# SBUF layout split over several pools with padded matmul operand tiles, a bfloat16 scratch for the squares, and a new matmul order in the second feed-forward block

A Trainium2 kernel in Tile, reviewed for correctness before it was run.

## The reference

~~~python
import jax, jax.numpy as jnp
from jax import lax
import numpy as np
D_MODEL = 2048
BATCH = 1
SEQ = 256
DEPTH = 1
HEAD_DIM = 64
MOBA_HEADS = 8
MOBA_BLOCK = 256
MOBA_TOPK = 3
MOBA_QCHUNK = 32
SB_HEADS = 8
SB_QBLOCK = 128
SWA_HEADS = 8
SWA_KV_HEADS = 2
SWA_WINDOW = 128
CONV_CH = 512
CONV_K = 3
D_FF = 5632
N_BRANCH = 4
EPS = 1e-6
MOBA_W = MOBA_HEADS * HEAD_DIM
SB_W = SB_HEADS * HEAD_DIM
SWA_QW = SWA_HEADS * HEAD_DIM
SWA_KVW = SWA_KV_HEADS * HEAD_DIM
BRANCH_W = 512
GATE_W = N_BRANCH * D_MODEL
IN_COLS = 3 * MOBA_W + 3 * SB_W + SWA_QW + 2 * SWA_KVW + 3 * CONV_CH + GATE_W
kernel_name = "hybrid_parallel_moba_stickbreak_swa_conv_macaron"
def _in_proj_splits():
    widths = [MOBA_W, MOBA_W, MOBA_W, SB_W, SB_W, SB_W, SWA_QW, SWA_KVW, SWA_KVW,
              CONV_CH, CONV_CH, CONV_CH]
    return [int(v) for v in np.cumsum(widths)]
def rms_norm(x, g):
    xf = x.astype(jnp.float32)
    y = xf * lax.rsqrt(jnp.mean(xf * xf, axis=-1, keepdims=True) + EPS)
    return (y * g.astype(jnp.float32)).astype(x.dtype)
def swiglu(x, w1, w3, w2):
    return (jax.nn.silu(x @ w1) * (x @ w3)) @ w2
def alibi_slopes(n):
    return 2.0 ** (-8.0 * jnp.arange(1, n + 1, dtype=jnp.float32) / n)
def moba_attention(q, k, v, slopes):
    bsz, seq, nh, dh = q.shape
    L = MOBA_BLOCK
    nb = -(-seq // L)
    pad = nb * L - seq
    n_sel = min(MOBA_TOPK, nb)
    qcl = MOBA_QCHUNK
    n_chunks = seq // qcl
    scale = dh ** -0.5
    q = q.transpose(0, 2, 1, 3)
    k = jnp.pad(k.transpose(0, 2, 1, 3), ((0, 0), (0, 0), (0, pad), (0, 0)))
    v = jnp.pad(v.transpose(0, 2, 1, 3), ((0, 0), (0, 0), (0, pad), (0, 0)))
    k_blocks = k.reshape(bsz, nh, nb, L, dh)
    v_blocks = v.reshape(bsz, nh, nb, L, dh)
    k_mean = jnp.mean(k_blocks.astype(jnp.float32), axis=3)
    gate = jnp.einsum('bhsd,bhnd->bhsn', q.astype(jnp.float32), k_mean)
    q_block = jnp.arange(seq) // L
    fully_past = jnp.arange(nb)[None, :] < q_block[:, None]
    gate = jnp.where(fully_past, gate, -jnp.inf)
    _, sel = lax.top_k(gate, n_sel)
    q_chunks = q.reshape(bsz, nh, n_chunks, qcl, dh).transpose(2, 0, 1, 3, 4)
    sel_chunks = sel.reshape(bsz, nh, n_chunks, qcl, n_sel).transpose(2, 0, 1, 3, 4)
    gather_blocks = jax.vmap(jax.vmap(lambda blocks, idx: blocks[idx]))
    def attend_chunk(args):
        c, q_c, sel_c = args
        t = c * qcl + jnp.arange(qcl)
        own = (c * qcl) // L
        k_own = lax.dynamic_slice_in_dim(k, own * L, L, axis=2)
        v_own = lax.dynamic_slice_in_dim(v, own * L, L, axis=2)
        d_own = t[:, None] - (own * L + jnp.arange(L))[None, :]
        lg_own = (jnp.einsum('bhqd,bhkd->bhqk', q_c, k_own,
                             preferred_element_type=jnp.float32) * scale
                  - slopes[:, None, None] * d_own)
        lg_own = jnp.where(d_own >= 0, lg_own, -jnp.inf)
        k_sel = gather_blocks(k_blocks, sel_c)
        v_sel = gather_blocks(v_blocks, sel_c)
        d_sel = t[:, None, None] - (sel_c[..., None] * L + jnp.arange(L))
        lg_sel = (jnp.einsum('bhqd,bhqrkd->bhqrk', q_c, k_sel,
                             preferred_element_type=jnp.float32) * scale
                  - slopes[:, None, None, None] * d_sel)
        keep = jnp.arange(n_sel) < own
        lg_sel = jnp.where(keep[:, None], lg_sel, -jnp.inf).reshape(bsz, nh, qcl, n_sel * L)
        p = jax.nn.softmax(jnp.concatenate([lg_sel, lg_own], axis=-1), axis=-1).astype(v.dtype)
        p_sel = p[..., :n_sel * L].reshape(bsz, nh, qcl, n_sel, L)
        p_own = p[..., n_sel * L:]
        return (jnp.einsum('bhqrk,bhqrkd->bhqd', p_sel, v_sel)
                + jnp.einsum('bhqk,bhkd->bhqd', p_own, v_own))
    out = lax.map(attend_chunk, (jnp.arange(n_chunks), q_chunks, sel_chunks))
    return out.transpose(1, 0, 3, 2, 4).reshape(bsz, seq, nh * dh)
def stick_breaking_attention(q, k, v):
    bsz, seq, nh, dh = q.shape
    scale = dh ** -0.5
    q = q.transpose(0, 2, 1, 3)
    k = k.transpose(0, 2, 1, 3)
    v = v.transpose(0, 2, 1, 3)
    outs = []
    for qb in range(seq // SB_QBLOCK):
        t0 = qb * SB_QBLOCK
        kl = t0 + SB_QBLOCK
        z = jnp.einsum('bhqd,bhkd->bhqk', q[:, :, t0:kl], k[:, :, :kl],
                       preferred_element_type=jnp.float32) * scale
        t = t0 + jnp.arange(SB_QBLOCK)
        causal = jnp.arange(kl)[None, :] < t[:, None]
        log_1m_beta = jnp.where(causal, jax.nn.log_sigmoid(-z), 0.0)
        after = lax.cumsum(log_1m_beta, axis=3, reverse=True) - log_1m_beta
        a = jnp.where(causal, jnp.exp(jax.nn.log_sigmoid(z) + after), 0.0)
        outs.append(jnp.einsum('bhqk,bhkd->bhqd', a.astype(v.dtype), v[:, :, :kl]))
    o = jnp.concatenate(outs, axis=2)
    return o.transpose(0, 2, 1, 3).reshape(bsz, seq, nh * dh)
def sliding_window_gqa(q, k, v, sinks, slopes):
    bsz, seq, nq, dh = q.shape
    nkv = k.shape[2]
    grp = nq // nkv
    W = SWA_WINDOW
    nblk = seq // W
    scale = dh ** -0.5
    qb = q.reshape(bsz, nblk, W, nkv, grp, dh)
    def with_prev(x):
        xb = x.reshape(bsz, nblk, W, nkv, dh)
        prev = jnp.pad(xb, ((0, 0), (1, 0), (0, 0), (0, 0), (0, 0)))[:, :-1]
        return jnp.concatenate([prev, xb], axis=2)
    kb = with_prev(k)
    vb = with_prev(v)
    dist = jnp.arange(W)[:, None] + W - jnp.arange(2 * W)[None, :]
    key_pos = (jnp.arange(nblk)[:, None] - 1) * W + jnp.arange(2 * W)[None, :]
    valid = (dist >= 0)[None] & (dist < W)[None] & (key_pos >= 0)[:, None, :]
    slope = slopes.reshape(nkv, grp)[None, None, :, :, None, None]
    logits = (jnp.einsum('bnqhgd,bnkhd->bnhgqk', qb, kb,
                         preferred_element_type=jnp.float32) * scale - slope * dist)
    logits = jnp.where(valid[None, :, None, None], logits, -jnp.inf)
    sink = sinks.astype(jnp.float32).reshape(nkv, grp)[None, None, :, :, None, None]
    m = jnp.maximum(jnp.max(logits, axis=-1, keepdims=True), sink)
    e = jnp.exp(logits - m)
    p = e / (jnp.sum(e, axis=-1, keepdims=True) + jnp.exp(sink - m))
    out = jnp.einsum('bnhgqk,bnkhd->bnqhgd', p.astype(v.dtype), vb)
    return out.reshape(bsz, seq, nq * dh)
def short_gated_conv(b_gate, c_gate, h, conv_w):
    u = c_gate * h
    y = lax.conv_general_dilated(u, conv_w, window_strides=(1,),
                                 padding=((CONV_K - 1, 0),),
                                 dimension_numbers=('NWC', 'WIO', 'NWC'),
                                 feature_group_count=u.shape[-1])
    return b_gate * y
def hybrid_mixer(xn, w_in, conv_w, sinks, w_branch, w_out):
    bsz, seq, _ = xn.shape
    proj = xn @ w_in
    (qa, ka, va, qb, kb, vb, qc, kc, vc, bg, cg, hd, gates) = jnp.split(
        proj, _in_proj_splits(), axis=-1)
    def heads(t, n):
        return t.reshape(bsz, seq, n, HEAD_DIM)
    slopes = alibi_slopes(SWA_HEADS + MOBA_HEADS)
    swa_slopes = slopes[:SWA_HEADS]
    moba_slopes = slopes[SWA_HEADS:]
    y_a = moba_attention(heads(qa, MOBA_HEADS), heads(ka, MOBA_HEADS),
                         heads(va, MOBA_HEADS), moba_slopes)
    y_b = stick_breaking_attention(heads(qb, SB_HEADS), heads(kb, SB_HEADS),
                                   heads(vb, SB_HEADS))
    y_c = sliding_window_gqa(heads(qc, SWA_HEADS), heads(kc, SWA_KV_HEADS),
                             heads(vc, SWA_KV_HEADS), sinks, swa_slopes)
    y_d = short_gated_conv(bg, cg, hd, conv_w)
    g = gates.reshape(bsz, seq, N_BRANCH, D_MODEL)
    branches = (y_a, y_b, y_c, y_d)
    merged = jax.nn.sigmoid(g[:, :, 0]) * (branches[0] @ w_branch[0])
    for n in range(1, N_BRANCH):
        merged = merged + jax.nn.sigmoid(g[:, :, n]) * (branches[n] @ w_branch[n])
    return merged @ w_out
def setup_inputs(seed: int = 0) -> dict:
    key = jax.random.key(seed)
    ks = jax.random.split(key, 16)
    def nrm(k, shape, scale):
        return jax.random.normal(k, shape, jnp.float32) * scale
    def gain(k, shape):
        return 1.0 + 0.02 * jax.random.normal(k, shape, jnp.float32)
    return {
        "x": nrm(ks[0], (BATCH, SEQ, D_MODEL), 1.0),
        "ffn1_norm": gain(ks[1], (DEPTH, D_MODEL)),
        "ffn1_w1": nrm(ks[2], (DEPTH, D_MODEL, D_FF), D_MODEL ** -0.5),
        "ffn1_w3": nrm(ks[3], (DEPTH, D_MODEL, D_FF), D_MODEL ** -0.5),
        "ffn1_w2": nrm(ks[4], (DEPTH, D_FF, D_MODEL), D_FF ** -0.5),
        "mix_norm": gain(ks[5], (DEPTH, D_MODEL)),
        "w_in": nrm(ks[6], (DEPTH, D_MODEL, IN_COLS), D_MODEL ** -0.5),
        "conv_w": nrm(ks[7], (DEPTH, CONV_K, 1, CONV_CH), CONV_K ** -0.5),
        "attn_sinks": nrm(ks[8], (DEPTH, SWA_HEADS), 1.0),
        "w_branch": nrm(ks[9], (DEPTH, N_BRANCH, BRANCH_W, D_MODEL), BRANCH_W ** -0.5),
        "w_out": nrm(ks[10], (DEPTH, D_MODEL, D_MODEL), D_MODEL ** -0.5),
        "ffn2_norm": gain(ks[11], (DEPTH, D_MODEL)),
        "ffn2_w1": nrm(ks[12], (DEPTH, D_MODEL, D_FF), D_MODEL ** -0.5),
        "ffn2_w3": nrm(ks[13], (DEPTH, D_MODEL, D_FF), D_MODEL ** -0.5),
        "ffn2_w2": nrm(ks[14], (DEPTH, D_FF, D_MODEL), D_FF ** -0.5),
        "final_norm": gain(ks[15], (D_MODEL,)),
    }
def reference(x, ffn1_norm, ffn1_w1, ffn1_w3, ffn1_w2, mix_norm, w_in, conv_w,
              attn_sinks, w_branch, w_out, ffn2_norm, ffn2_w1, ffn2_w3, ffn2_w2,
              final_norm):
    h = x
    for l in range(DEPTH):
        h = h + 0.5 * swiglu(rms_norm(h, ffn1_norm[l]), ffn1_w1[l], ffn1_w3[l], ffn1_w2[l])
        h = h + hybrid_mixer(rms_norm(h, mix_norm[l]), w_in[l], conv_w[l],
                             attn_sinks[l], w_branch[l], w_out[l])
        h = h + 0.5 * swiglu(rms_norm(h, ffn2_norm[l]), ffn2_w1[l], ffn2_w3[l], ffn2_w2[l])
    return rms_norm(h, final_norm)
_drawn_inputs = setup_inputs
def setup_inputs(seed=0):
    import zlib
    import numpy as np
    out = dict(_drawn_inputs(seed))
    spreads = {}
    factors = {'ffn1_norm': 5.253,
     'mix_norm': 2.99,
     'ffn2_norm': 21.617,
     'final_norm': 20.821,
     'attn_sinks': 52.614}
    for name, (base, spread) in spreads.items():
        noise = np.random.default_rng([zlib.crc32(name.encode()), seed]).standard_normal(out[name].shape)
        drawn = base * np.exp(spread * noise) if base else spread * noise
        out[name] = __import__('jax').numpy.asarray(drawn.astype(out[name].dtype))
    for name, factor in factors.items():
        out[name] = (out[name] * factor).astype(out[name].dtype)
    return out
~~~

## The kernel before

This version passed the check below.

~~~python
from contextlib import ExitStack
import concourse.bass as bass
import concourse.tile as tile
from concourse import mybir
from concourse.masks import make_identity
from concourse._compat import with_exitstack
F32 = mybir.dt.float32
F32R = mybir.dt.float32r
AF = mybir.ActivationFunctionType
OP = mybir.AluOpType
AX = mybir.AxisListType
P = 128
D = 2048
S = 256
NT = S // P
DFF = 5632
NK = D // P
NF = DFF // P
NQ = 512
KB = 2
LA = 2
HD = 64
WARM = 10
EPS = 1e-6
BIG = 1e30
QSCALE = HD ** -0.5
QA, KA, VA, QB, KBR, VB, QC = (i * 512 for i in range(7))
KC = 3584
BG, CG, HH = 3840, 4352, 4864
GATE = 5376
@with_exitstack
def hybrid_mixer_kernel(
    ctx: ExitStack,
    tc: tile.TileContext,
    x: bass.AP,
    ffn1_norm: bass.AP,
    ffn1_w1: bass.AP,
    ffn1_w3: bass.AP,
    ffn1_w2: bass.AP,
    mix_norm: bass.AP,
    w_in: bass.AP,
    conv_w: bass.AP,
    attn_sinks: bass.AP,
    w_branch: bass.AP,
    w_out: bass.AP,
    ffn2_norm: bass.AP,
    ffn2_w1: bass.AP,
    ffn2_w3: bass.AP,
    ffn2_w2: bass.AP,
    final_norm: bass.AP,
    out: bass.AP,
):
    nc = tc.nc
    sb = ctx.enter_context(tc.tile_pool(name="sb", bufs=1))
    ps = ctx.enter_context(tc.tile_pool(name="ps", bufs=4, space=bass.MemoryType.PSUM))
    ctx.enter_context(tc.manual_schedule())
    ident = sb.tile([P, P], F32, name="ident")
    make_identity(nc, ident)
    gain = sb.tile([NK, P], F32, name="gain")
    nc.sync.dma_start(gain, ffn1_norm[0].rearrange("(k p) -> k p", p=P))
    vecs = sb.tile([44, P], F32, name="vecs")
    sinks = sb.tile([P, 8], F32, name="sinks")
    vt = sb.tile([P, 60], F32, name="vt")
    gains = [vt[:, i * NK:(i + 1) * NK] for i in range(3)]
    taps = vt[:, 48:60]
    xr = {(t, c): sb.tile([P, NQ], F32, name=f"x{t}_{c}") for c in range(4) for t in range(NT)}
    def load_vectors():
        for i, g in enumerate((mix_norm, ffn2_norm)):
            nc.scalar.dma_start(vecs[i * NK:(i + 1) * NK, :], g[0].rearrange("(k p) -> k p", p=P))
        nc.scalar.dma_start(vecs[32:44, :], conv_w[0, :, 0, :].rearrange("j (k p) -> (j k) p", p=P))
        nc.scalar.dma_start(sinks, bass.AP(tensor=attn_sinks.tensor, offset=attn_sinks.offset,
                                           ap=[[0, P], [1, 8]]))
    def columns(dst, src, n):
        tp = ps.tile([P, NQ], F32, name="wk")
        nc.tensor.transpose(tp[:, :n], src, ident[:n, :n])
        nc.vector.tensor_copy(dst, tp[:, :n])
    dist_a = sb.tile([P, 384], F32, name="dist_a")
    dist_c = sb.tile([P, 384], F32, name="dist_c")
    strict = sb.tile([P, P], F32, name="strict")
    uneg = sb.tile([P, P], F32, name="uneg")
    nones = sb.tile([P, P], F32, name="nones")
    mhalf = sb.tile([P, 2], F32, name="mhalf")
    def constants():
        nc.gpsimd.memset(mhalf, -0.5)
        nc.gpsimd.iota(dist_a[:, :P], pattern=[[-1, P]], base=0, channel_multiplier=1,
                       allow_small_or_imprecise_dtypes=True)
        nc.gpsimd.iota(dist_a[:, P:], pattern=[[-1, S]], base=P, channel_multiplier=1,
                       allow_small_or_imprecise_dtypes=True)
        for lo, n, b in ((0, P, 0), (P, S, P)):
            nc.gpsimd.affine_select(out=dist_a[:, lo:lo + n], in_=dist_a[:, lo:lo + n],
                                    pattern=[[-1, n]], compare_op=OP.is_ge, fill=BIG, base=b,
                                    channel_multiplier=1)
        nc.gpsimd.tensor_copy(dist_c, dist_a)
        nc.gpsimd.affine_select(out=dist_c[:, P:2 * P], in_=dist_a[:, P:2 * P], pattern=[[1, P]],
                                compare_op=OP.is_gt, fill=BIG, base=0, channel_multiplier=-1)
        nc.gpsimd.memset(nones, -1.0)
        nc.gpsimd.memset(strict, 1.0)
        nc.gpsimd.affine_select(out=strict, in_=strict, pattern=[[1, P]], compare_op=OP.is_gt,
                                fill=0.0, base=0, channel_multiplier=-1)
        nc.gpsimd.affine_select(out=uneg, in_=nones, pattern=[[-1, P]], compare_op=OP.is_gt,
                                fill=0.0, base=0, channel_multiplier=1)
    blocks = []
    after = {}
    chains = []
    posts = {}
    class Group:
        def __init__(self, w, row0, nk, col0, n, stat, done):
            self.n, self.nk, self.stat, self.done = n, nk, stat, done
            self.ps = None
            for k0 in range(0, nk, KB):
                ap = w[row0 + k0 * P:row0 + (k0 + KB) * P, col0:col0 + n]
                blocks.append([self, k0, ap.rearrange("(k p) n -> p k n", p=P), None, None])
    raws = {}
    def load(i):
        if i < 8 and i % 2 == 0:
            for t in range(NT):
                c = i // 2
                nc.sync.dma_start(xr[t, c], x[0, t * P:(t + 1) * P, c * NQ:(c + 1) * NQ])
        if i < len(blocks):
            g, k0, ap = blocks[i][:3]
            raws[i] = sb.tile([P, KB, NQ], F32, name="raw", bufs=6)
            if i == 0:
                for k in range(KB):
                    nc.sync.dma_start(raws[i][:, k, :g.n], ap[:, k])
            else:
                nc.sync.dma_start(raws[i][:, :, :g.n], ap)
    def split(i):
        if i < len(blocks):
            n = blocks[i][0].n
            raw = raws.pop(i)[:, :, :n]
            left = len(blocks) - i
            if LA < left <= n_last:
                hi = [sb.tile([P, NT, S], F32R, name="xhi", bufs=8) for _ in range(KB)]
                lo = [sb.tile([P, NT, S], F32R, name="xlo", bufs=8) for _ in range(KB)]
                hi = [h.rearrange("p t s -> p (t s)") for h in hi]
                lo = [h.rearrange("p t s -> p (t s)") for h in lo]
                pieces = [(h, l, raw[:, k]) for k, (h, l) in enumerate(zip(hi, lo))]
            else:
                hi = sb.tile([P, KB, NQ], F32R, name="whi", bufs=LA + 1)[:, :, :n]
                lo = sb.tile([P, KB, NQ], F32R, name="wlo", bufs=LA + 1)[:, :, :n]
                pieces = [(hi, lo, raw)]
                if i == 0:
                    pieces = [(hi[:, k], lo[:, k], raw[:, k]) for k in range(KB)]
                hi, lo = ([a[:, k] for k in range(KB)] for a in (hi, lo))
            for h, l, r in pieces:
                nc.scalar.copy(h, r)
                nc.vector.tensor_sub(l, r, h.bitcast(F32))
            blocks[i][3:] = [hi, lo]
    def multiply(i, tiles=range(NT)):
        g, k0, _, hi, lo = blocks[i]
        if g.ps is None:
            g.ps = [ps.tile([P, NQ], F32, name="acc") for _ in range(NT)]
        for k in range(k0, k0 + KB):
            for t in tiles:
                sh, sl = g.stat(k, t)
                o = g.ps[t][:, :g.n]
                wh, wl = hi[k - k0], lo[k - k0]
                nc.tensor.matmul(o, sl, wh, start=(k == 0), stop=False)
                nc.tensor.matmul(o, sh, wl, start=False, stop=False)
                nc.tensor.matmul(o, sh, wh, start=False, stop=(k == g.nk - 1))
        return k0 + KB == g.nk
    now = [0]
    def later(d, f, *a):
        posts.setdefault(now[0] + d, []).append((f, a))
    def run_chains():
        for ch in chains[:2]:
            if ch[1] <= now[0]:
                try:
                    gap = next(ch[0])
                    ch[1] = now[0] + gap
                except StopIteration:
                    chains.remove(ch)
                return
    def split_to(hi, lo, src, scale=None):
        if scale is None:
            nc.scalar.copy(hi, src)
            nc.vector.tensor_sub(lo, src, hi.bitcast(F32))
        else:
            nc.scalar.activation(hi, src, AF.Copy, scale=scale)
            nc.vector.scalar_tensor_tensor(lo, src, scale, hi.bitcast(F32), op0=OP.mult,
                                           op1=OP.subtract)
    class Norm:
        def __init__(self, i):
            self.i = i
            self.ss = sb.tile([P, NT, 4], F32, name=f"ss{i}")
            self.r = sb.tile([P, NT], F32, name=f"rstd{i}")
            self.hi, self.lo = {}, {}
        def squares(self, c, tiles=range(NT)):
            for t in tiles:
                junk = sb.tile([P, NQ], F32, name="junk")
                nc.scalar.activation(junk, xr[t, c], AF.Square, accum_out=self.ss[:, t, c:c + 1])
        def rstd(self, t0=0, t1=NT):
            ts = slice(t0, t1)
            v = sb.tile([P, t1 - t0], F32, name=f"var{self.i}_{t0}")
            nc.vector.tensor_reduce(v, self.ss[:, ts], axis=AX.X, op=OP.add)
            nc.vector.tensor_scalar(v, v, 1.0 / D, EPS, op0=OP.mult, op1=OP.add)
            r = self.r[:, ts]
            nc.gpsimd.tensor_tensor(r, v, mhalf[:, ts], op=OP.pow)
            e = sb.tile([P, t1 - t0], F32, name=f"err{self.i}_{t0}")
            nc.vector.tensor_mul(e, r, r)
            nc.vector.tensor_mul(e, e, v)
            nc.vector.tensor_scalar(e, e, -0.5, 1.5, op0=OP.mult, op1=OP.add)
            nc.vector.tensor_mul(r, r, e)
        def transposed(self, c, halves=(0, 1)):
            for j in halves:
                tp = ps.tile([P, 2, S], F32, name="wk")
                for k in range(2):
                    for t in range(NT):
                        o = (2 * j + k) * P
                        nc.tensor.transpose(tp[:, k, t * P:(t + 1) * P], xr[t, c][:, o:o + P], ident)
                hi = sb.tile([P, 2, S], F32R, name="xhi", bufs=8)
                lo = sb.tile([P, 2, S], F32R, name="xlo", bufs=8)
                for k in range(2):
                    kt = 4 * c + 2 * j + k
                    split_to(hi[:, k], lo[:, k], tp[:, k], gains[self.i][:, kt:kt + 1])
                    self.hi[kt], self.lo[kt] = hi[:, k], lo[:, k]
        def stat(self, k, t):
            s = slice(t * P, (t + 1) * P)
            return self.hi[k][:, s], self.lo[k][:, s]
    class Parts:
        def __init__(self):
            self.hi, self.lo = {}, {}
        def chunk(self, c):
            if c not in self.hi:
                self.hi[c] = sb.tile([P, 4, S], F32R, name="hhi", bufs=5)
                self.lo[c] = sb.tile([P, 4, S], F32R, name="hlo", bufs=5)
            return self.hi[c], self.lo[c]
        def fill(self, c, src):
            hi, lo = self.chunk(c)
            for j in range(2):
                tp = ps.tile([P, 2, S], F32, name="wk")
                for k in range(2):
                    for t in range(NT):
                        o = (2 * j + k) * P
                        nc.tensor.transpose(tp[:, k, t * P:(t + 1) * P], src[t][:, o:o + P], ident)
                split_to(hi[:, 2 * j:2 * j + 2], lo[:, 2 * j:2 * j + 2], tp)
        def stat(self, base):
            def f(k, t):
                c, j = divmod(base + k, 4)
                s = slice(t * P, (t + 1) * P)
                return self.hi[c][:, j, s], self.lo[c][:, j, s]
            return f
    def tmp(n=NQ, name="tmp"):
        return sb.tile([P, NQ], F32, name=name, bufs=6)
    def swiglu(norm, w1, w3, w2, finish):
        for part, (c0, c1) in enumerate(((0, 4), (4, 8), (8, 11))):
            h = Parts()
            for c in range(c0, c1):
                act = {}
                def gated(p, act=act):
                    for t in range(NT):
                        sig = tmp()
                        nc.scalar.activation(sig, p[t], AF.Sigmoid, scale=norm.r[:, t:t + 1])
                        act[t] = tmp()
                        nc.vector.scalar_tensor_tensor(act[t], p[t], norm.r[:, t:t + 1], sig,
                                                       op0=OP.mult, op1=OP.mult)
                def product(p, act=act, i=c - c0, h=h):
                    hs = {}
                    for t in range(NT):
                        hs[t] = tmp()
                        nc.vector.scalar_tensor_tensor(hs[t], p[t], norm.r[:, t:t + 1], act[t],
                                                       op0=OP.mult, op1=OP.mult)
                    later(2, h.fill, i, hs)
                Group(w1[0], 0, NK, c * NQ, NQ, norm.stat, gated)
                Group(w3[0], 0, NK, c * NQ, NQ, norm.stat, product)
            for c in range(4):
                def add(p, tiles=range(NT), c=c, part=part):
                    for t in tiles:
                        nc.vector.scalar_tensor_tensor(xr[t, c], p[t], 0.5, xr[t, c], op0=OP.mult,
                                                       op1=OP.add)
                    if part == 2:
                        finish(c, tiles)
                Group(w2[0], c0 * NQ, (c1 - c0) * 4, c * NQ, NQ, h.stat(0), add)
    def next_norm(norm):
        def f(c, tiles):
            norm.squares(c)
            if c == 3:
                norm.rstd()
            later(2, norm.transposed, c)
        return f
    y = {n: Parts() for n in range(4)}
    def y_part(n):
        return y[n].chunk(0)
    def mixer(norm, finish):
        r8 = sb.tile([P, NT], F32, name="r8")
        def proj(scale, dst):
            def f(p):
                for t in range(NT):
                    o = dst(t)
                    nc.scalar.activation(o, p[t][:, :o.shape[-1]], AF.Copy, scale=scale[:, t:t + 1])
            return f
        def tposed(dst, src, blks):
            for j in range(0, blks, 2):
                n = min(2, blks - j)
                tp = ps.tile([P, 2, S], F32, name="wk")
                for k in range(n):
                    for t in range(NT):
                        o = (j + k) * P
                        nc.tensor.transpose(tp[:, k, t * P:(t + 1) * P], src[t][:, o:o + P], ident)
                nc.vector.tensor_copy(dst[:, j:j + n], tp[:, :n])
        def to_heads(col, scale, name, n=NQ):
            box = []
            def f(p):
                st = {}
                for t in range(NT):
                    st[t] = tmp()
                    nc.scalar.activation(st[t], p[t], AF.Copy, scale=scale[:, t:t + 1])
                box.append(sb.tile([P, 4, S], F32, name=name, bufs=2 if name == "q" else 1))
                later(2, tposed, box[0], st, 4)
            Group(w_in[0], 0, NK, col, NQ, norm.stat, f)
            return box
        def values(col, then):
            def f(p):
                dst = sb.tile([P, NT, NQ], F32, name="v")
                for t in range(NT):
                    nc.vector.tensor_scalar_mul(dst[:, t], p[t], norm.r[:, t:t + 1])
                then(dst)
            Group(w_in[0], 0, NK, col, NQ, norm.stat, f)
        def at(*shape):
            return sb.tile([P, *shape], F32, name="at", bufs=5)
        def start(g):
            chains.append([g, now[0] + 2])
        cv = {}
        def conv_in(key):
            def f(p):
                cv[key] = {}
                for t in range(NT):
                    cv[key][t] = tmp()
                    if key != "u":
                        nc.scalar.activation(cv[key][t], p[t], AF.Copy, scale=norm.r[:, t:t + 1])
                    else:
                        nc.vector.scalar_tensor_tensor(cv[key][t], p[t], norm.r[:, t:t + 1],
                                                       cv["c"][t], op0=OP.mult, op1=OP.mult)
                if key == "u":
                    for j in range(2):
                        start(conv(j))
            return f
        def conv(j):
            hi, lo = y_part(3)
            ut = at(2, S + 2)
            nc.vector.memset(ut[:, :, :2], 0.0)
            tp = ps.tile([P, 2, S], F32, name="wk")
            tb = ps.tile([P, 2, S], F32, name="wk")
            for k in range(2):
                for t in range(NT):
                    o = (2 * j + k) * P
                    nc.tensor.transpose(tp[:, k, t * P:(t + 1) * P], cv["u"][t][:, o:o + P], ident)
                    nc.tensor.transpose(tb[:, k, t * P:(t + 1) * P], cv["b"][t][:, o:o + P], ident)
            nc.scalar.copy(ut[:, :, 2:], tp)
            o = at(2, S)
            for k in range(2):
                b = 2 * j + k
                nc.vector.tensor_scalar_mul(o[:, k], ut[:, k, 2:], taps[:, 8 + b:9 + b])
                for i in (1, 0):
                    nc.vector.scalar_tensor_tensor(o[:, k], ut[:, k, i:i + S],
                                                   taps[:, 4 * i + b:4 * i + b + 1], o[:, k],
                                                   op0=OP.mult, op1=OP.add)
            nc.vector.tensor_mul(o, o, tb)
            split_to(hi[:, 2 * j:2 * j + 2], lo[:, 2 * j:2 * j + 2], o)
            yield 1
        def weighted(n, pair, pT, v, heads):
            hi, lo = y_part(n)
            o = ps.tile([P, NQ], F32, name="wk")
            for h in range(2):
                rows, cols = slice(h * HD, (h + 1) * HD), slice(heads[h] * HD, (heads[h] + 1) * HD)
                nc.tensor.matmul(o[rows, :S], v[:, 0, cols], pT[:, h, :S], start=True, stop=False)
                nc.tensor.matmul(o[rows, P:S], v[:, 1, cols], pT[:, h, S:], start=False, stop=True)
            split_to(hi[:, pair], lo[:, pair], o[:, :S])
        def softmax(n, pair, qT, kT, v, dist, slopes, sink, vheads):
            lg = at(2, 384)
            sc = [ps.tile([P, NQ], F32, name="wk") for _ in range(2)]
            for h in range(2):
                q = qT[h * HD:(h + 1) * HD, pair, :]
                k = kT[h * HD:(h + 1) * HD]
                nc.tensor.matmul(sc[h][:, :P], q[:, :P], k[:, :P], start=True, stop=True)
                nc.tensor.matmul(sc[h][:, P:384], q[:, P:], k, start=True, stop=True)
            for h in range(2):
                nc.vector.scalar_tensor_tensor(lg[:, h], dist, -slopes[2 * pair + h],
                                               sc[h][:, :384], op0=OP.mult, op1=OP.add)
            yield 1
            st = sb.tile([P, 4, 2, 2], F32, name="st", bufs=3)
            m, l = st[:, 0], st[:, 1]
            nc.vector.tensor_reduce(m[:, 0], lg[:, :, :P], axis=AX.X, op=OP.max)
            nc.vector.tensor_reduce(m[:, 1], lg[:, :, P:], axis=AX.X, op=OP.max)
            if sink is not None:
                sk = sink[:, None, 2 * pair:2 * pair + 2].to_broadcast([P, 2, 2])
                nc.vector.tensor_max(m, m, sk)
            nc.vector.tensor_scalar_mul(m, m, -1.0)
            if sink is not None:
                nc.vector.tensor_tensor(st[:, 2], m, sk, op=OP.add)
            yield 1
            if sink is not None:
                nc.scalar.activation(st[:, 3], st[:, 2], AF.Exp)
            for h in range(2):
                for t, a, b in ((0, 0, P), (1, P, 384)):
                    nc.scalar.activation(lg[:, h, a:b], lg[:, h, a:b], AF.Exp,
                                         bias=m[:, t, h:h + 1], accum_out=l[:, t, h:h + 1])
            yield 1
            if sink is not None:
                nc.vector.tensor_add(l, l, st[:, 3])
            nc.vector.reciprocal(l, l)
            for h in range(2):
                for t, a, b in ((0, 0, P), (1, P, 384)):
                    nc.vector.tensor_scalar_mul(lg[:, h, a:b], lg[:, h, a:b], l[:, t, h:h + 1])
            yield 1
            pT = at(2, 384)
            for h in range(2):
                tp = ps.tile([P, NQ], F32, name="wk")
                for i in range(3):
                    b = slice(i * P, (i + 1) * P)
                    nc.tensor.transpose(tp[:, b], lg[:, h, b], ident)
                if h:
                    nc.vector.tensor_copy(pT[:, h], tp[:, :384])
                else:
                    nc.scalar.copy(pT[:, h], tp[:, :384])
            yield 1
            weighted(n, pair, pT, v, vheads)
            yield 1
        def sticks(n, pair, qT, kT, v):
            z = [ps.tile([P, NQ], F32, name="wk") for _ in range(2)]
            for h in range(2):
                q = qT[h * HD:(h + 1) * HD, pair, :]
                k = kT[h * HD:(h + 1) * HD]
                nc.tensor.matmul(z[h][:, :S], k[:, :P], q, start=True, stop=True)
                nc.tensor.matmul(z[h][:, S:384], k[:, P:], q[:, P:], start=True, stop=True)
            e = at(2, 384)
            for h in range(2):
                nc.scalar.activation(e[:, h], z[h][:, :384], AF.Abs)
            nc.scalar.activation(e, e, AF.Exp, scale=-1.0)
            yield 1
            nc.scalar.activation(e, e, AF.Ln, bias=1.0)
            yield 1
            def diagonal(a):
                d = a.rearrange("p h (b c) -> p h b c", c=P)[:, :, 0:3:2, :]
                nc.vector.tensor_mul(d, d, strict[:, None, None, :].to_broadcast([P, 2, 2, P]))
            sp = at(2, 384)
            for h in range(2):
                nc.vector.scalar_tensor_tensor(sp[:, h], z[h][:, :384], 0.0, e[:, h], op0=OP.max,
                                               op1=OP.add)
            diagonal(sp)
            yield 1
            ls = at(2, 384)
            for h in range(2):
                nc.vector.scalar_tensor_tensor(ls[:, h], z[h][:, :384], 0.0, e[:, h], op0=OP.min,
                                               op1=OP.subtract)
            yield 1
            af = [ps.tile([P, NQ], F32, name="wk") for _ in range(2)]
            for h in range(2):
                nc.tensor.matmul(af[h][:, :S], uneg, sp[:, h, :S], start=True, stop=False)
                nc.tensor.matmul(af[h][:, P:S], nones, sp[:, h, S:], start=False, stop=True)
                nc.tensor.matmul(af[h][:, S:384], uneg, sp[:, h, S:], start=True, stop=True)
            for h in range(2):
                nc.vector.tensor_add(ls[:, h], ls[:, h], af[h][:, :384])
            yield 1
            nc.scalar.activation(ls, ls, AF.Exp)
            yield 1
            diagonal(ls)
            yield 1
            weighted(n, pair, ls, v, (2 * pair, 2 * pair + 1))
            yield 1
        merged = {}
        mt = Parts()
        order = (3, 2, 0, 1)
        def branches(n):
            for c in range(4):
                g = {}
                def gate(p, g=g):
                    for t in range(NT):
                        g[t] = tmp()
                        nc.scalar.activation(g[t], p[t], AF.Sigmoid, scale=norm.r[:, t:t + 1])
                def branch(p, g=g, n=n, c=c):
                    for t in range(NT):
                        if n == order[0]:
                            merged[t, c] = sb.tile([P, NQ], F32, name=f"merged{t}_{c}")
                            nc.vector.tensor_mul(merged[t, c], g[t], p[t])
                        else:
                            nc.vector.tensor_mul(g[t], g[t], p[t])
                            nc.vector.tensor_add(merged[t, c], merged[t, c], g[t])
                    if n == order[-1]:
                        later(2, mt.fill, c, {t: merged[t, c] for t in range(NT)})
                Group(w_in[0], 0, NK, GATE + n * D + c * NQ, NQ, norm.stat, gate)
                Group(w_branch[0, n], 0, 4, c * NQ, NQ, y[n].stat(0), branch)
        slopes = [2.0 ** (-8.0 * i / 16) for i in range(1, 17)]
        def scaled(p):
            nc.vector.tensor_scalar_mul(r8, norm.r, QSCALE)
            conv_in("b")(p)
        Group(w_in[0], 0, NK, BG, NQ, norm.stat, scaled)
        Group(w_in[0], 0, NK, CG, NQ, norm.stat, conv_in("c"))
        Group(w_in[0], 0, NK, HH, NQ, norm.stat, conv_in("u"))
        qc = to_heads(QC, r8, "q")
        kc = sb.tile([P, 2, S], F32, name="kc")
        vc = sb.tile([P, NT, P], F32, name="vc")
        def kv_c(p):
            st = {}
            for t in range(NT):
                st[t] = tmp()
                d = st[t][:, :S].rearrange("p (h r e) -> p h r e", h=2, r=2)
                src = p[t][:, :P].rearrange("p (h e) -> p h e", h=2)
                for i in range(2):
                    nc.scalar.activation(d[:, :, i], src, AF.Copy, scale=norm.r[:, t:t + 1])
                nc.vector.tensor_scalar_mul(vc[:, t], p[t][:, P:S], norm.r[:, t:t + 1])
            later(2, tposed, kc, st, 2)
            for pair in range(4):
                chains.append([softmax(2, pair, qc[0], kc[:, pair // 2, :], vc, dist_c, slopes[:8],
                                       sinks, (pair // 2, pair // 2)), now[0] + 4])
        Group(w_in[0], 0, NK, KC, S, norm.stat, kv_c)
        qa = to_heads(QA, r8, "q")
        ka = to_heads(KA, norm.r, "k")
        def run_a(va):
            for pair in range(4):
                start(softmax(0, pair, qa[0], ka[0][:, pair, :], va, dist_a, slopes[8:], None,
                              (2 * pair, 2 * pair + 1)))
        values(VA, run_a)
        branches(order[0])
        qb = to_heads(QB, r8, "q")
        kb = to_heads(KBR, norm.r, "k")
        def run_b(vb):
            for pair in range(4):
                start(sticks(1, pair, qb[0], kb[0][:, pair, :], vb))
        values(VB, run_b)
        for n in order[1:]:
            branches(n)
        for c in range(4):
            def add(p, c=c):
                for t in range(NT):
                    nc.vector.tensor_add(xr[t, c], xr[t, c], p[t])
                finish(c, None)
            Group(w_out[0], 0, NK, c * NQ, NQ, mt.stat(0), add)
    fin = Norm(3)
    fg = {}
    def final(c, tiles):
        fin.squares(c, tiles)
        for t in tiles:
            nc.vector.tensor_mul(xr[t, c], xr[t, c], fg[c // 2][:, c % 2])
            if c == 3:
                fin.rstd(t, t + 1)
                for i in (3, 0, 1, 2):
                    if i == 2:
                        nc.scalar.activation(xr[t, i], xr[t, i], AF.Copy, scale=fin.r[:, t:t + 1])
                    else:
                        nc.vector.tensor_scalar_mul(xr[t, i], xr[t, i], fin.r[:, t:t + 1])
                    nc.sync.dma_start(out[0, t * P:(t + 1) * P, i * NQ:(i + 1) * NQ], xr[t, i])
    def load_final_gain():
        for i in range(2):
            fg[i] = sb.tile([P, 2, NQ], F32, name="q", bufs=2)
            nc.scalar.dma_start(fg[i], bass.AP(tensor=final_norm.tensor,
                                               offset=final_norm.offset + i * 2 * NQ,
                                               ap=[[0, P], [NQ, 2], [1, NQ]]))
    norms = [Norm(i) for i in range(3)]
    swiglu(norms[0], ffn1_w1, ffn1_w3, ffn1_w2, next_norm(norms[1]))
    mixer(norms[1], next_norm(norms[2]))
    n_mixer = len(blocks)
    swiglu(norms[2], ffn2_w1, ffn2_w3, ffn2_w2, final)
    n_last = blocks[-1][0].nk // KB
    for i in range(5):
        load(i)
    load_vectors()
    ready = sb.tile([P, 1], F32, name="ready")
    nc.scalar.copy(ready, ident[:, :1])
    warm = ps.tile([P, NQ], F32, name="wk")
    for _ in range(WARM):
        nc.tensor.matmul(warm[:, :P], ident, ident, start=True, stop=True)
    constants()
    columns(gains[0], gain, NK)
    for i in range(LA):
        norms[0].transposed(0, (i,))
        split(i)
    for i in range(len(blocks)):
        now[0] = i
        load(i + 5)
        split(i + LA)
        if 0 < i < 7:
            c, j = divmod(i + 1, 2)
            norms[0].transposed(c, (j,))
            if j:
                norms[0].squares(c - 1)
        if i == 7:
            norms[0].squares(3)
            norms[0].rstd()
            columns(vt[:, NK:], vecs, 44)
        g = blocks[i][0]
        if i + n_last < len(blocks):
            if multiply(i):
                g.done(g.ps)
        elif multiply(i, (0,)):
            g.done(g.ps, (0,))
            for j in range(n_last):
                multiply(i + 1 - n_last + j, (1,))
            g.done(g.ps, (1,))
        for f, a in posts.pop(i, []):
            f(*a)
        run_chains()
        if i == n_mixer + 40:
            load_final_gain()
    assert not posts and not chains
_INS = ["x", "ffn1_norm", "ffn1_w1", "ffn1_w3", "ffn1_w2", "mix_norm", "w_in", "conv_w",
        "attn_sinks", "w_branch", "w_out", "ffn2_norm", "ffn2_w1", "ffn2_w3", "ffn2_w2",
        "final_norm"]
_OUTS = [((1, 256, 2048), "float32")]
def kernel(**inputs):
    import numpy as _np
    import concourse.bacc as _bacc
    import concourse.tile as _tile
    from concourse import mybir as _mybir
    from concourse.bass_utils import run_bass_kernel_spmd as _run
    nc = _bacc.Bacc("TRN2", target_bir_lowering=False, num_devices=1)
    arrays, args = {}, []
    for name in _INS:
        a = _np.ascontiguousarray(inputs[name])
        arrays[f"in_{name}_dram"] = a
        args.append(nc.dram_tensor(f"in_{name}_dram", a.shape, _mybir.dt.from_np(a.dtype), kind="ExternalInput").ap())
    for i, (shape, dtype) in enumerate(_OUTS):
        dt = _mybir.dt.from_np(_np.dtype(dtype))
        args.append(nc.dram_tensor(f"out_{i}_dram", shape, dt, kind="ExternalOutput").ap())
    with _tile.TileContext(nc) as tc:
        hybrid_mixer_kernel(tc, *args)
    r = _run(nc, [arrays], core_ids=[0])
    got = tuple(r.results[0][f"out_{i}_dram"] for i in range(len(_OUTS)))
    return got[0]
~~~

## The change

The change fixes where the hot buffers sit in SBUF. Some of the constants go in one pool, the weight staging and hidden-activation tiles in a second, and the matmul operand pairs in a third, where each operand slot gets 64 bytes of padding. The throwaway output of the square activation becomes bfloat16 to pay for that padding. In the second feed-forward block the three split-precision products now alternate between the two row tiles, so consecutive matmuls go to different PSUM banks.

~~~diff
--- before.py
+++ after.py
@@ -50,18 +50,21 @@
     final_norm: bass.AP,
     out: bass.AP,
 ):
     nc = tc.nc
+    first = ctx.enter_context(tc.tile_pool(name="first", bufs=1))
+    hs = ctx.enter_context(tc.tile_pool(name="hs", bufs=1))
+    ops = ctx.enter_context(tc.tile_pool(name="ops", bufs=1))
     sb = ctx.enter_context(tc.tile_pool(name="sb", bufs=1))
     ps = ctx.enter_context(tc.tile_pool(name="ps", bufs=4, space=bass.MemoryType.PSUM))
     ctx.enter_context(tc.manual_schedule())
-    ident = sb.tile([P, P], F32, name="ident")
+    ident = first.tile([P, P], F32, name="ident")
     make_identity(nc, ident)
     gain = sb.tile([NK, P], F32, name="gain")
     nc.sync.dma_start(gain, ffn1_norm[0].rearrange("(k p) -> k p", p=P))
     vecs = sb.tile([44, P], F32, name="vecs")
-    sinks = sb.tile([P, 8], F32, name="sinks")
-    vt = sb.tile([P, 60], F32, name="vt")
+    sinks = first.tile([P, 8], F32, name="sinks")
+    vt = first.tile([P, 60], F32, name="vt")
     gains = [vt[:, i * NK:(i + 1) * NK] for i in range(3)]
     taps = vt[:, 48:60]
     xr = {(t, c): sb.tile([P, NQ], F32, name=f"x{t}_{c}") for c in range(4) for t in range(NT)}
     def load_vectors():
@@ -73,14 +76,14 @@
     def columns(dst, src, n):
         tp = ps.tile([P, NQ], F32, name="wk")
         nc.tensor.transpose(tp[:, :n], src, ident[:n, :n])
         nc.vector.tensor_copy(dst, tp[:, :n])
-    dist_a = sb.tile([P, 384], F32, name="dist_a")
-    dist_c = sb.tile([P, 384], F32, name="dist_c")
+    dist_a = first.tile([P, 384], F32, name="dist_a")
+    dist_c = first.tile([P, 384], F32, name="dist_c")
     strict = sb.tile([P, P], F32, name="strict")
     uneg = sb.tile([P, P], F32, name="uneg")
     nones = sb.tile([P, P], F32, name="nones")
-    mhalf = sb.tile([P, 2], F32, name="mhalf")
+    mhalf = first.tile([P, 24], F32, name="mhalf")
     def constants():
         nc.gpsimd.memset(mhalf, -0.5)
         nc.gpsimd.iota(dist_a[:, :P], pattern=[[-1, P]], base=0, channel_multiplier=1,
                        allow_small_or_imprecise_dtypes=True)
@@ -110,16 +113,22 @@
             for k0 in range(0, nk, KB):
                 ap = w[row0 + k0 * P:row0 + (k0 + KB) * P, col0:col0 + n]
                 blocks.append([self, k0, ap.rearrange("(k p) n -> p k n", p=P), None, None])
     raws = {}
+    def wide(name):
+        t = ops.tile([P, KB * NQ + 16], F32R, name=name, bufs=LA + 1)
+        return t[:, :KB * NQ].rearrange("p (k n) -> p k n", k=KB)
+    def narrow(name):
+        t = ops.tile([P, 2 * S + 16], F32R, name=name, bufs=8)
+        return t[:, :2 * S].rearrange("p (k s) -> p k s", k=2)
     def load(i):
         if i < 8 and i % 2 == 0:
             for t in range(NT):
                 c = i // 2
                 nc.sync.dma_start(xr[t, c], x[0, t * P:(t + 1) * P, c * NQ:(c + 1) * NQ])
         if i < len(blocks):
             g, k0, ap = blocks[i][:3]
-            raws[i] = sb.tile([P, KB, NQ], F32, name="raw", bufs=6)
+            raws[i] = hs.tile([P, KB, NQ], F32, name="raw", bufs=6)
             if i == 0:
                 for k in range(KB):
                     nc.sync.dma_start(raws[i][:, k, :g.n], ap[:, k])
             else:
@@ -129,16 +138,16 @@
             n = blocks[i][0].n
             raw = raws.pop(i)[:, :, :n]
             left = len(blocks) - i
             if LA < left <= n_last:
-                hi = [sb.tile([P, NT, S], F32R, name="xhi", bufs=8) for _ in range(KB)]
-                lo = [sb.tile([P, NT, S], F32R, name="xlo", bufs=8) for _ in range(KB)]
+                hi = [narrow("xhi") for _ in range(KB)]
+                lo = [narrow("xlo") for _ in range(KB)]
                 hi = [h.rearrange("p t s -> p (t s)") for h in hi]
                 lo = [h.rearrange("p t s -> p (t s)") for h in lo]
                 pieces = [(h, l, raw[:, k]) for k, (h, l) in enumerate(zip(hi, lo))]
             else:
-                hi = sb.tile([P, KB, NQ], F32R, name="whi", bufs=LA + 1)[:, :, :n]
-                lo = sb.tile([P, KB, NQ], F32R, name="wlo", bufs=LA + 1)[:, :, :n]
+                hi = wide("whi")[:, :, :n]
+                lo = wide("wlo")[:, :, :n]
                 pieces = [(hi, lo, raw)]
                 if i == 0:
                     pieces = [(hi[:, k], lo[:, k], raw[:, k]) for k in range(KB)]
                 hi, lo = ([a[:, k] for k in range(KB)] for a in (hi, lo))
@@ -150,8 +159,16 @@
         g, k0, _, hi, lo = blocks[i]
         if g.ps is None:
             g.ps = [ps.tile([P, NQ], F32, name="acc") for _ in range(NT)]
         for k in range(k0, k0 + KB):
+            if i >= n_mixer and len(tiles) == NT:
+                wh, wl = hi[k - k0], lo[k - k0]
+                for j in range(3):
+                    for t in tiles:
+                        sh, sl = g.stat(k, t)
+                        nc.tensor.matmul(g.ps[t][:, :g.n], (sl, sh, sh)[j], (wh, wl, wh)[j],
+                                         start=(k == 0 and j == 0), stop=(k == g.nk - 1 and j == 2))
+                continue
             for t in tiles:
                 sh, sl = g.stat(k, t)
                 o = g.ps[t][:, :g.n]
                 wh, wl = hi[k - k0], lo[k - k0]
@@ -186,9 +203,9 @@
             self.r = sb.tile([P, NT], F32, name=f"rstd{i}")
             self.hi, self.lo = {}, {}
         def squares(self, c, tiles=range(NT)):
             for t in tiles:
-                junk = sb.tile([P, NQ], F32, name="junk")
+                junk = sb.tile([P, NQ], mybir.dt.bfloat16, name="junk")
                 nc.scalar.activation(junk, xr[t, c], AF.Square, accum_out=self.ss[:, t, c:c + 1])
         def rstd(self, t0=0, t1=NT):
             ts = slice(t0, t1)
             v = sb.tile([P, t1 - t0], F32, name=f"var{self.i}_{t0}")
@@ -207,10 +224,10 @@
                 for k in range(2):
                     for t in range(NT):
                         o = (2 * j + k) * P
                         nc.tensor.transpose(tp[:, k, t * P:(t + 1) * P], xr[t, c][:, o:o + P], ident)
-                hi = sb.tile([P, 2, S], F32R, name="xhi", bufs=8)
-                lo = sb.tile([P, 2, S], F32R, name="xlo", bufs=8)
+                hi = narrow("xhi")
+                lo = narrow("xlo")
                 for k in range(2):
                     kt = 4 * c + 2 * j + k
                     split_to(hi[:, k], lo[:, k], tp[:, k], gains[self.i][:, kt:kt + 1])
                     self.hi[kt], self.lo[kt] = hi[:, k], lo[:, k]
@@ -221,10 +238,10 @@
         def __init__(self):
             self.hi, self.lo = {}, {}
         def chunk(self, c):
             if c not in self.hi:
-                self.hi[c] = sb.tile([P, 4, S], F32R, name="hhi", bufs=5)
-                self.lo[c] = sb.tile([P, 4, S], F32R, name="hlo", bufs=5)
+                self.hi[c] = hs.tile([P, 4, S], F32R, name="hhi", bufs=5)
+                self.lo[c] = hs.tile([P, 4, S], F32R, name="hlo", bufs=5)
             return self.hi[c], self.lo[c]
         def fill(self, c, src):
             hi, lo = self.chunk(c)
             for j in range(2):
~~~

## The check

The check is the build for the chip, then a run in the instruction-level simulator with its race detector on. The run must end, and the outputs must be finite and agree with the reference within bounds. The ways it can end:

A. it passes
B. a data race: two accesses to the same memory (SBUF, PSUM or DRAM) that nothing orders, a PSUM bank conflict among them
C. a semaphore race: a wait that different increments can meet, or an increment or clear that is not ordered with a wait and can change what the wait sees
D. deadlock or hang: instructions wait on each other for ever, whether the build finds the cycle, the simulator stops, or the run times out
E. NaN or inf turns up in an output or on the way
F. wrong values: finite, but they differ from the reference by more than the check allows
G. a read of memory that was never written or still holds another tile's data, or an access out of bounds
H. the build refuses the kernel: no space, an operand or instruction that the hardware rules do not allow, or a check of the builder such as low-precision accumulation
I. the chip stops the program with an error

## The review, before the run

**Space (least trusted place).** The earlier version nearly fills SBUF, so the bytes per partition were counted with each tile padded to 32 bytes.
- Large items before the change: `x` 16384, `raw` 24576, `whi`/`wlo` 24576, `xhi`/`xlo` 32768, `hhi`/`hlo` 40960, `tmp` 12288, `q` 8192, `k` and `v` 8192, `at` 15360, `merged` 16384.
- With the small tiles the total is about 212096.
- The Trainium skill's SBUF page gives 224 KiB less 16 KiB of descriptor scratch, which is 212992.
- `wide` grows a slot from 4096 to 4160 bytes. Six slots add 384.
- `narrow` grows a slot from 2048 to 2112 bytes. Sixteen slots add 1024.
- `mhalf` goes from 32 to 96 bytes, adding 64. `junk` in bfloat16 returns 1024.
- The net is +448, for a total near 212544, with about 448 bytes spare.

It fits unless something unseen, such as constant operands, reserves more than that. Without the smaller `junk` it would overflow by about 576, so the shrink is needed.

**New matmul order.** For `i >= n_mixer` with both tiles, `j` is outer and `t` inner.
- The operands `(sl, sh, sh)[j], (wh, wl, wh)[j]` are the same three products in the same order per tile.
- `start=(k == 0 and j == 0)` fires once per tile and `stop` once, on the last product.
- Each `acc` tile is [128, 512] fp32, exactly one bank. The skill's PSUM page says a start clears bits only within its own bank and the quadrants written. The two open groups therefore cannot clear each other, and the old code already alternated them per `k`.
- `acc` tile 0 is still first written before tile 1. Four `acc` and four `wk` banks make eight.
- The tail calls with `(0,)` and `(1,)` have length 1 and take the old path. The return value is unchanged.
- `n_mixer` is a closure variable assigned before the main loop, the only caller of `multiply`.

**Slots and deadlock.** Tags and counts match the old ones: `raw` 6, `whi`/`wlo` 3, `xhi`/`xlo` 8, `hhi`/`hlo` 5. `split(i + LA)` reuses the slot of block i−1, whose matmuls are earlier in program order. In the tail, `left` runs 6 to 3: four blocks of two `narrow` tiles, exactly eight. The norm's last readers of those slots come earlier.

**Views.** `t[:, :KB * NQ].rearrange(...)` has strides 512 and 1 inside a 1040-element row. The tail's `"p t s -> p (t s)"` merges strides 256 and 1, which are contiguous. `bitcast(F32)` keeps the element size. The 16 padding elements are neither written nor read. Slot starts stay multiples of 64 bytes within the pool.

**Names.** The pool `hs` is shadowed only by the local `hs = {}` inside `product`, which does not use the pool. `load` and `Parts.chunk` see the pool.

**`mhalf`.** The memset covers all 24 columns; `mhalf[:, ts]` reads at most the first two.

**`junk` in bfloat16.** Nothing reads it. `accum_out=self.ss[...]` stays fp32, and the skill's activation-table page says the accumulator sums fp32 results. An fp32 accumulator should give the low-precision check no cause. Even if rounded squares were summed, 2048 rounding errors would average to a few 1e-5 in the mean square, and about 2e-5 in the reciprocal root. No top-k decision depends on it, since the sequence is a single MoBA block.

**Races.** No semaphore is written by hand. Moving a tile to another pool leaves its accesses tracked, and the same engines touch the same tiles. No new PSUM reader overlaps a writer of its bank.

Chances: A 0.89, B 0.01, C 0.01, D 0.01, E 0.005, F 0.02, G 0.01, H 0.04, I 0.005.

Forecast: A

## The result

The version passed the check. It also gave the right result on a Trainium2 chip.

## Which parts matter

Each of these was run through the same check:

- the change without its part at lines 121 to 134 (from `raws[i] = sb.tile([P, KB, NQ], F32, name="raw", bufs=6)`) of the kernel before: was refused by the build ("ValueError: Not enough space for pool "sb" with 138.3125 kb per partition, max_allocated=0 in MemoryType.SB. There was 106.59375 kb per partition left /   Pool allocated at kernel.py:57 /   line 633, in kernel: hybrid_mixer_kernel(tc, *args)")
- the change without its part at lines 190 to 226 (from `junk = sb.tile([P, NQ], F32, name="junk")`) of the kernel before: was refused by the build ("ValueError: Not enough space for pool "sb" with 155.3125 kb per partition, max_allocated=0 in MemoryType.SB. There was 122.59375 kb per partition left /   Pool allocated at kernel.py:57 /   line 633, in kernel: hybrid_mixer_kernel(tc, *args)")

## Why

**Space is the tight place, and the two refusals give its exact size.** Counted per partition, the full change puts 3968 bytes in `first`, 65536 in `hs`, 58752 in `ops` and 84288 in `sb`, which is 212544 in all. The Trainium skill's SBUF page gives 224 KiB less 16 KiB of scratch, or 212992.

The run without lines 121 to 134 puts `raw` (24576) and `split`'s `xhi`/`xlo` (32768) back in `sb`. That predicts 84288 + 57344 = 141632 bytes, which is exactly the printed 138.3125 kb. `Norm.transposed` still calls `narrow`, so the operand pairs exist in both `sb` and `ops`. The printed 106.59375 kb left is 109152 bytes. The counted pools before `sb` take 103680, so 160 bytes are used by something not counted.

The run without lines 190 to 226 returns `junk` to fp32, `hhi`/`hlo` (40960) to `sb`, and the norm's `xhi`/`xlo` to `sb`. The count gives 159040 bytes, the printed 155.3125 kb. The 122.59375 kb left implies the same 160 bytes. The shortfalls are 32480 = 32768 − 288 and 33504 = 32768 + 1024 − 288.

The full change therefore fits with 288 bytes to spare. Both refusals come mainly from the operand pairs being allocated in two pools. They do not test the placement or the padding itself.

**The padding is mostly paid for by `junk`.** `wide` adds 6 × 64 bytes, `narrow` adds 16 × 64 and `mhalf` adds 64, for 1472 together. The bfloat16 `junk` gives back 1024. With fp32 `junk` and nothing else changed, the total would exceed the space by 736 bytes (arithmetic; not run alone). Nothing reads `junk`. The sum goes to `self.ss`, which stays fp32, and the skill's activation-table page says the accumulator adds fp32 results.

**One allocation site per tag.** A tag shares its slots within one pool. `split` and `Norm.transposed` both take `xhi`/`xlo`, and both now call `narrow`, so the eight slots per tag stay shared. Converting only one of the two callers is the slip that breaks the build, and both runs show it.

**Slot reuse at the tail.** `n_last` is 6, because the last groups have `nk` = 12 and `KB` = 2. `LA < left <= n_last` selects `left` 6 to 3, which is four blocks of two tiles and exactly eight slots per tag. The norm's last readers of those slots are the last `w3` group, earlier in code order. This logic is unchanged.

**The new matmul order.** Per row tile the products remain `sl·wh`, `sh·wl`, `sh·wh`. `start=(k == 0 and j == 0)` is true once per tile, and `stop` is true once, on the last product. Each `acc` tile is one full 2 KiB bank, so one tile's start cannot clear the other's bits. A start tied only to `k == 0` would restart the sum for every `j` and discard earlier products (not run). The one-tile tail passes have `len(tiles)` 1 and take the old loop.

**Views.** `t[:, :KB * NQ].rearrange(...)` leaves the last 16 elements out, so no one reads the unwritten padding. An engine read of the whole padded row would have met memory never written (not run).

**Not settled.** No run isolates the matmul order, the padding or the enlarged `mhalf`, and none shows a speed effect. What holds the 160 bytes is not shown.

## On a chip

The skill's PSUM page says the chip raises no error if one start clears another group's bits, so a mistake in the interleaved order would show only in the values. This version also gave the right result on a Trainium2 chip, which agrees with the reading that the two groups, in different banks, do not disturb each other.

## The review in hindsight

The review forecast A and was right. The deciding step was the byte count under "Space": adding up the tiles, pricing the padding at 384 + 1024 + 64, and crediting 1024 for `junk`. The review counted one total and not each pool; the pool counts under Why add up to the same 212544, and the refusals confirm their figure for `sb` to the byte.

The margin was slightly off. The review said "about 448 bytes spare" and an overflow "by about 576" without the smaller `junk`. The printed space left implies 160 more bytes in use, so the figures are 288 and 736. It did name the reason for doubt, "unless something unseen, such as constant operands, reserves more than that", but put no number on it; what those bytes are remains unshown. With a margin this thin, that was the likeliest place for the forecast to fail, as the review's 0.04 for H also said.

The matmul order was closed by the right lines, `start` and `stop` once per tile and one bank per `acc` tile. The review did not say that both callers of `xhi`/`xlo` must move to the same pool, which is the dependence the refusals expose.

## What to carry to other kernels

When tiles move between pools, count bytes per partition for every pool and tag, with padding, and leave room for some bytes that the code does not show. A tag shares slots only inside its pool, so every site that allocates it must move together, or its whole set of slots is allocated twice. When matmuls of two accumulation groups are interleaved, check that start and stop each fire once per group and that the groups lie in different banks or in different quadrants of a bank.
